# A change to a kernel

A Trainium2 kernel in raw Bass. Each change is traced through the code before it is run; then its result is given, and at the end why.

## The inputs

From the reference program:

~~~python
D_MODEL = 1024
BATCH = 1
SEQ = 256
DEPTH = 2
N_MIXERS = 2
N_META = 16
N_HEADS = 16
QK_NOPE_DIM = 64
QK_ROPE_DIM = 32
QK_HEAD_DIM = QK_NOPE_DIM + QK_ROPE_DIM
V_HEAD_DIM = 64
Q_LORA_RANK = 384
KV_LORA_RANK = 256
ROPE_THETA = 10000.0
Q_BLOCK = 128
POOL_WINDOWS = (2, 4, 8, 16)
N_POOL_GROUPS = len(POOL_WINDOWS)
POOL_GROUP_DIM = D_MODEL // N_POOL_GROUPS
D_FF = 2816
CONV_WIDTH = 3
NORM_EPS = 1e-6
N_MLA_LAYERS = len(range(0, DEPTH, N_MIXERS))
N_POOL_LAYERS = DEPTH - N_MLA_LAYERS
DEPTH_2 = 1
GLA_HEADS = 4
GLA_DK = 64
GLA_DV = 128
GLA_QK_DIM = GLA_HEADS * GLA_DK
GLA_V_DIM = GLA_HEADS * GLA_DV
GATE_RANK = 16
GATE_NORMALIZER = 16.0
CHUNK = 64
CONV_DIM = 512
IN_SPLITS = (GLA_QK_DIM, GLA_QK_DIM, GLA_V_DIM, GLA_V_DIM, GATE_RANK, CONV_DIM, CONV_DIM, CONV_DIM)
IN_DIM = sum(IN_SPLITS)
MIX_DIM = GLA_V_DIM + CONV_DIM
FFN_HIDDEN = int(math.ceil(8 * D_MODEL / 3 / 256) * 256)
PLE_DIM = 256
_drawn_inputs = setup_inputs
def setup_inputs(seed=0):
    out = dict(first_inputs(seed))
    for name, value in second_inputs(seed + 1).items():
        if name != "x":
            out[name + "_2"] = value
    return out
def setup_inputs(seed=0):
    import zlib
    import numpy as np
    out = dict(_drawn_inputs(seed))
    spreads = {}
    factors = {'ffn_conv_b': 4.541, 'b_gate_2': 7.221, 'gn_g_2': 7.096, 'ln2_g_2': 3.187, 'ln3_g_2': 8.0}
    for name, (base, spread) in spreads.items():
        noise = np.random.default_rng([zlib.crc32(name.encode()), seed]).standard_normal(out[name].shape)
        drawn = base * np.exp(spread * noise) if base else spread * noise
        out[name] = __import__('jax').numpy.asarray(drawn.astype(out[name].dtype))
    for name, factor in factors.items():
        out[name] = (out[name] * factor).astype(out[name].dtype)
    return out
~~~

## The kernel

This version passes the check below. Parts that the changes do not touch are left out, as marked.

~~~python
from contextlib import ExitStack
import numpy as np
import concourse.bass as bass
from concourse import mybir
F32 = mybir.dt.float32
F32R = mybir.dt.float32r
I32 = mybir.dt.int32
ALU = mybir.AluOpType
ACT = mybir.ActivationFunctionType
AX = mybir.AxisListType.X
LOOPED = ("e", "fpost0", "fpost1")
P = 128
D = 1024
# ... lines 14 to 19 stand in the diff
QR, KVR = 384, 256
QC, KC = QR // P, KVR // P
TQ = 96
QT = [(0, 96), (96, 96), (192, 80)]
TT = [(0, P), (P, P), (2 * P, T1 - 2 * P)]
# ... lines 25 to 27 left out
SCALE = float(NOPE + ROPE) ** -0.5
# ... lines 29 to 36 left out
NORM_BANK, R_BANK = 6, 7
# ... lines 38 to 66 left out
FIRST_UNIT, FIRST_BLOCK, UNITS, BLOCKS = {}, {}, [], []
for _name, _units, _tiles, _blocks, _eng in STREAM:
    FIRST_UNIT[_name], FIRST_BLOCK[_name] = len(UNITS), len(BLOCKS)
    for _u in range(_units):
        _n = len(UNITS)
        for _b in range(_blocks):
            BLOCKS.append(dict(unit=_n, eng=_eng, bank=(3 * (_n % 2) + _b) % 6,
                               freed=1 + sum(1 for x in BLOCKS if x["eng"] == _eng)))
        UNITS.append(dict(name=_name, u=_u, tiles=_tiles, first=len(BLOCKS) - _blocks, blocks=_blocks))
# ... lines 76 to 80 left out
class Steps:
    def __init__(self, engine, sem, marks):
        self.engine, self.sem, self.marks = engine, sem, marks
# ... lines 84 to 91 left out
    def step(self, name=None):
        self.n += 1
        if name is not None:
            self.marks[name] = (self.engine, self.n, self.label if self.i is not None else None)
        return self.sem, 1
    def now(self):
        return self.sem, self.n if self.i is None else self.i * self.stride + self.n
def program(nc, dram, marks, final):
    ctx = ExitStack()
    with ctx:
# ... lines 102 to 106 left out
        def done(name, i=None):
            engine, n, loop = marks.get(name, ("scalar", 1, None))
            stride = marks.get(("stride", engine, loop), 1)
            if final and name not in marks:
                raise KeyError(name)
            if isinstance(i, tuple):
                i, n = i[0], n - i[1] * stride
            return step_sems[engine], n if i is None else i * stride + n
        products = sem("products")
        high_parts, low_parts_v, low_parts_g = sem("high_parts"), sem("low_parts_v"), sem("low_parts_g")
        freed = {"v": sem("freed_v"), "a": sem("freed_a")}
# ... lines 118 to 123 left out
        out_written = sem("out_written")
# ... lines 125 to 129 left out
        ones = sb("ones", [P, P])
        h = sb("h", [P, DC, T1])
        m = sb("m", [P, DC, T1])
        uh = sb("u_high", [P, DC, T1], F32R)
        ul = sb("u_low", [P, DC, T1], F32R)
        acc = sb("acc", [P, 2, 3 * P])
        sq = sb("sq", [P, 2, 3 * P])
        rows = sb("r_rows", [P, T1])
        nx = sb("norm_x", [P, 8])
# ... lines 139 to 145 left out
        ur = sb("conv_in", [P, 2, 2 + T1])
        cv = sb("conv_out", [P, 2, T1])
        xf = sb("x_full", [P, T1])
        mla = ExitStack()
        Q = sb("q_heads", [96, NH, T1], stack=mla)
        K = sb("k_heads", [96, NH, T1], stack=mla)
        V = sb("v_tokens", [96, 3, D], stack=mla)
# ... lines 153 to 187 left out
        bank = [ctx.enter_context(nc.psum_tensor(f"bank{b}", [P, 512], F32)) for b in range(8)]
        def pcol(name, j=0, n=1):
            return par[:, bass.ds(PCOLS[name] + j, n)]
# ... lines 191 to 197 left out
        def _(sp):
# ... lines 199 to 207 left out
            for name, units, tiles, _, _ in STREAM:
                n0, cols, src = FIRST_UNIT[name], tiles * P, dram["w_" + name]
# ... lines 210 to 221 left out
                else:
                    with sp.Fori(0, units // 2) as i:
                        for k in range(2):
                            n = 2 * i + (n0 + k)
                            slot_free(n)
                            sp.dma_start(raw[(n0 + k) % 2][:, 0:cols], src[2 * i + k, :, :])\
                                .then_inc(loaded[(n0 + k) % 2], 16)
                if name == "down0":
                    sp.wait_ge(*done("att out 7 low"))
                    sp.dma_start(wm[:, :, :], dram["window_means"]).then_inc(tables_in, 16)
                if name == "down1":
                    sp.wait_ge(products, through(FIRST_UNIT["pool"]))
                    sp.dma_start(lmask[:, :, :], dram["lmask"]).then_inc(tables_in, 16)
                    sp.dma_start(wgu[:, :], dram["wgu"]).then_inc(tables_in, 16)
# ... lines 236 to 246 stand in the diff
            return (j, None) if j < 2 or j >= FC - 2 else (f"k{j % 2}", (j - 2) // 2)
        def up_turns(eng, S, l, turn):
            for j in range(2):
                turn(j, up_place(j), up_place(j - 1) if j else None)
            with eng.Fori(0, (FC - 4) // 2) as i:
                S.enter(f"up{l}", i)
                for k in range(2):
                    turn(2 * i + (2 + k), (f"k{k}", i), ("k0", i) if k else ("k1", (i, 1)))
                S.leave((FC - 4) // 2)
            for j in range(FC - 2, FC):
                turn(j, up_place(j), up_place(j - 1))
        @block.tensor
        def _(pe):
# ... lines 260 to 276 left out
            def unit(n, T, xs, chunk_ready=None, middle=None, i=None, order=None):
                U = UNITS[n]
# ... lines 279 to 283 left out
                for at, k in enumerate(order or range(kc)):
# ... lines 285 to 288 left out
                    for b in range(nb):
                        hi, lo = weights(n, k * nb + b)
                        last = three(bank[BLOCKS[U["first"] + b]["bank"]][:, 0:T], hi, lo,
                                     xs[0][:, k, 0:T], xs[1][:, k, 0:T], at == 0, at == kc - 1)
                        if at == kc - 1:
                            last.then_inc(products, 1)
            def blocks_in_turn(n, T, operands, kc):
                U = UNITS[n]
                parts_ready(n)
                for b in range(U["blocks"]):
                    bank_free(U["first"] + b)
                    for k in range(kc):
                        hi, lo = weights(n, k * U["blocks"] + b)
                        rhi, rlo = operands(b, k)
                        last = three(bank[BLOCKS[U["first"] + b]["bank"]][:, 0:T], hi, lo, rhi, rlo,
                                     k == 0, k == kc - 1)
# ... lines 305 to 318 stand in the diff
                for c, out in enumerate(outs):
                    last = nc.tensor.matmul(out, ones[:, :], diag[:, c * P:c * P + out.shape[1]], start=True, stop=True)
                last.then_inc(*S.step(f"{name} rows"))
            def token_rows(b, n, at=0):
                return [bank[b][:, at + i * P:at + min((i + 1) * P, n)] for i in range(-(-n // P))]
# ... lines 324 to 329 left out
            def squares(a, n):
                return [acc[:, a, i * P:(i + 1) * P] for i in range(-(-n // P))]
            def ffn_up(l, T, sums_name):
                n0 = FIRST_UNIT[f"up{l}"]
                us = (uh, ul)
                unit(n0, T, us, u_ready(sums_name))
                norm_sums(sums_name, f"{sums_name} acc {DC - 2}", squares(0, T), True)
                unit(n0 + 1, T, us, None, lambda: norm_rows(sums_name, token_rows(R_BANK, T)))
                with pe.Fori(0, (FC - 2) // 2) as i:
                    for k in range(2):
                        unit(n0 + 2 + k, T, us, i=i)
            def ffn_down(l, T):
                n0 = FIRST_UNIT[f"down{l}"]
                def x_ready(j):
                    k, i = up_place(j + 1 if l < 2 else j)
                    pe.wait_ge(*done(f"x high {l} {k}", i))
                    pe.wait_ge(*done(f"x low {l} {k}", i))
                unit(n0, T, (xh, xl), x_ready)
                unit(n0 + 1, T, (xh, xl))
                with pe.Fori(0, (DC - 2) // 2) as i:
                    for k in range(2):
                        unit(n0 + 2 + k, T, (xh, xl), i=i)
# ... lines 352 to 376 left out
            for half in range(2):
                for t, (q0, nq) in enumerate(QT):
# ... lines 379 to 381 left out
                    for k in range(KC):
# ... lines 383 to 386 left out
                        last = nc.tensor.matmul(out, ul[:, QC + k, toks], wh[n % 2][:, at],
# ... lines 388 to 392 left out
            for s in range(-1, NH + 2):
                if s + 1 < NH:
# ... lines 395 to 398 left out
                    for out, (q0, nq) in ((X[0:96, 0:96], QT[0]), (X[0:96, 96:288], QT[1]), (Y[0:80, 0:T1], QT[2])):
                        last = nc.tensor.matmul(out, Q[:, g, q0:q0 + nq], K[:, g, 0:q0 + nq], start=True, stop=True)
                    last.then_inc(*S.step(f"scores {g}"))
                if s >= 2:
# ... lines 403 to 409 left out
                    for c, (k0, nk) in enumerate(QT):
                        last = nc.tensor.matmul(o[:, k0:T1], V[0:nk, c, g * VD:(g + 1) * VD],
# ... lines 412 to 414 left out
                if 1 <= s <= NH:
# ... lines 416 to 421 left out
                    for out, t, c in ((bank[4][0:96, 0:96], 0, 0), (bank[4][0:96, 96:192], 1, 0),
# ... lines 423 to 425 left out
                        src = Pp[0:nq, g % 2, at[t] + 96 * c:at[t] + 96 * c + nk]
                        last = nc.tensor.transpose(out, src, ident[0:nq, 0:nq])
# ... lines 428 to 441 left out
            first = UNITS[n]["first"]
            parts_ready(n)
            for half in range(2):
                for t, (t0, nt_) in enumerate(TT):
                    b = first + half * len(TT) + t
                    bank_free(b)
                    for g in range(2 * half, 2 * half + 2):
                        out = bank[BLOCKS[b]["bank"]][0:nt_, (g % 2) * 256:(g % 2) * 256 + 256]
                        for k in range(2):
# ... lines 451 to 455 left out
                            last = nc.tensor.matmul(out, ul[:, 2 * g + k, toks], wh[n % 2][:, at],
                                                    start=False, stop=k == 1)
                    last.then_inc(products, 1)
# ... lines 459 to 461 left out
            for c in range(DC):
                half, g = c // 4, c // 2
                pe.wait_ge(freed["a"], BLOCKS[first + half * len(TT) + len(TT) - 1]["freed"])
                b = first + 2 * len(TT) + c
                bank_free(b)
                for t, (t0, nt_) in enumerate(TT):
                    last = nc.tensor.matmul(bank[BLOCKS[b]["bank"]][:, t0:T1], pz[0:nt_, t, c * P:(c + 1) * P],
                                            wm[0:nt_, g, WIN_AT[t]:WIN_AT[t] + T1 - t0],
                                            start=t == 0, stop=t == len(TT) - 1)
# ... lines 471 to 480 stand in the diff
                    pe.wait_ge(*done("gate inputs"))
                else:
                    pe.wait_ge(*done(f"level {l} q"))
                    pe.wait_ge(*done(f"level {l} k"))
                    pe.wait_ge(*done(f"level {LEVEL_BEFORE[l]} kept 1"))
                qs, ks = (gq, gk) if l == DIAGONAL else (ql, kl)
                for half in range(2):
                    part = slice(64 * half, 64 * half + 64)
                    for pair in range(2):
                        for i in range(2):
# ... lines 491 to 494 left out
                            last = nc.tensor.matmul(bank[6 + half][:, o:o + P],
# ... lines 496 to 507 left out
            for pair in range(2):
                last = nc.tensor.matmul(bank[6][:, pair * SEQ:(pair + 1) * SEQ], wgu[:, pair * P:(pair + 1) * P],
                                        glr[0:16, :], start=True, stop=True)
            last.then_inc(*S.step("gate logits"))
            for v in range(2):
                n = FIRST_UNIT["gin_v"] + v
                parts_ready(n)
                for t in range(2):
# ... lines 516 to 518 left out
                    for k in range(DC):
# ... lines 520 to 522 left out
                        last = nc.tensor.matmul(out, ul[:, k, toks], wh[n % 2][:, at], start=False, stop=k == DC - 1)
                    last.then_inc(products, 1)
            def gla_out():
                pe.wait_ge(*done(f"level {LEVEL_ORDER[8]} kept 1"))
                pe.wait_ge(freed["a"], BLOCKS[FIRST_BLOCK["gin_v"] + 3]["freed"])
                for head in range(GH):
# ... lines 529 to 535 left out
                    last = nc.tensor.matmul(o[:, at + P:at + 2 * P], gv[:, 1, ch],
# ... lines 537 to 578 left out
        def _(act):
            S = Steps("scalar", step_sems["scalar"], marks)
            def high(n, i=None, first=None, middle=None):
                cols, U = UNITS[n]["tiles"] * P, UNITS[n]
                at = 16 * (n // 2 + 1)
                act.wait_ge(loaded[n % 2], at if i is None else 16 * i + at)
                if n >= 2:
                    at = through(n - 2)
                    act.wait_ge(products, at if i is None else i * 2 * UNITS[n - 2]["blocks"] + at)
                split = first_half(n) if first else 0
                if first:
                    nc.scalar.activation(wh[n % 2][:, 0:split], raw[n % 2][:, 0:split], ACT.Copy).then_inc(*S.step(first))
                if middle:
                    middle()
                nc.scalar.activation(wh[n % 2][:, split:cols], raw[n % 2][:, split:cols], ACT.Copy).then_inc(high_parts, 1)
            def block_done(b, i=None, stride=0):
                act.wait_ge(products, b + 1 if i is None else i * stride + (b + 1))
            def square(name, c, src, T, sem_and_1, k=None, i=None):
                if i is not None and name != "e":
                    act.wait_ge(*done(f"{name} acc {k}", (i, 1)))
                elif i is not None:
                    pass
                elif c >= 2 and name in LOOPED:
                    act.wait_ge(*done(f"{name} acc {c % 2}", (DC - 4) // 2))
                elif c >= 2:
                    act.wait_ge(*done(f"{name} acc {c - 2}"))
                nc.scalar.activation(sq[:, (c if k is None else k) % 2, 0:T], src, ACT.Square).then_inc(*sem_and_1)
            def u_high(name, c, T, t0, gain, k=None, i=None):
                label = c if k is None else k
                if i is not None:
                    act.wait_ge(*done(f"{name} acc {k}", (i, 1)))
                nc.scalar.activation(uh[:, c, 0:T], h[:, c, t0:t0 + T], ACT.Copy, scale=pcol(gain, c))\
# ... lines 611 to 617 stand in the diff
                    block_done(b, i, stride)
                    nc.scalar.activation(sq[:, c % 2, 0:T1], src, ACT.Square, scale=scale)\
# ... lines 620 to 629 stand in the diff
                    act.wait_ge(*done(f"x full {l} {k}", i))
                    nc.scalar.activation(xh[:, j, 0:T], xf[:, 0:T], ACT.Copy).then_inc(*S.step(f"x high {l} {k}"))
                def turn(j, place, before):
# ... lines 633 to 646 stand in the diff
                        if before is not None:
                            x_high(place, j - 1)
                        act.wait_ge(*done(f"taps {l} 0 {k}", i))
                        nc.scalar.activation(cv[:, 0, 0:T], cv[:, 0, 0:T], ACT.Silu).then_inc(*S.step(f"silu {l} {k}"))
                    else:
                        x_high(place, j)
                def silu(n, i, k):
                    B = BLOCKS[UNITS[n]["first"]]
                    act.wait_ge(freed["v"], B["freed"] if i is None else 4 * i + B["freed"])
                    nc.scalar.activation(cv[:, 0, 0:T], ur[:, 0, 2:2 + T], ACT.Silu).then_inc(*S.step(f"silu {l} {k}"))
                nc.scalar.activation(warm[:, :], ident[:, 0:1], ACT.Silu).then_inc(*S.step())
                up_turns(act, S, l, turn)
                if conv:
                    x_high(up_place(FC), FC - 1)
            def ffn_down(l):
                n0, b0 = FIRST_UNIT[f"down{l}"], FIRST_BLOCK[f"down{l}"]
                with act.Fori(0, (DC - 2) // 2) as i:
                    S.enter(f"down{l}", i)
                    for k in range(2):
                        post(f"fpost{l}", 2 * i + k, n0 + k, b0 + k, f"ffn_post{l}", k, i, 2)
                        high(n0 + k + 2, i)
                    S.leave((DC - 2) // 2)
                for c in range(DC - 2, DC):
                    post(f"fpost{l}", c, n0 + c, b0 + c, f"ffn_post{l}")
                    high(n0 + c + 2)
# ... lines 672 to 704 left out
            def heads_out(name, dst):
                for b in range(8):
                    block_done(FIRST_BLOCK[name] + b)
                    src = bank[BLOCKS[FIRST_BLOCK[name] + b]["bank"]]
# ... lines 709 to 716 left out
            for s in range(NH + 4):
# ... lines 718 to 726 left out
                if s < NH:
                    act.wait_ge(*done(f"neg max {s}"))
                    X, Y = bank[s % 2], bank[2 + s % 2]
                    for t, src in enumerate((X[0:96, 0:96], X[0:96, 96:288], Y[0:80, 0:T1])):
                        nq, at, w = QT[t][1], (0, 96, 288)[t], src.shape[1]
                        step = S.step(f"exp {s}")
                        nc.scalar.activation(Pp[0:nq, s % 2, at:at + w], src, ACT.Exp, bias=nb[0:nq, s % 2, t:t + 1],
                                             scale=SCALE, accum_out=sm[0:nq, s % 2, t:t + 1]).then_inc(*step)
# ... lines 735 to 753 left out
            for half in range(2):
                for t, (t0, nt_) in enumerate(TT):
                    b = FIRST_BLOCK["pool"] + half * len(TT) + t
                    block_done(b)
                    nc.scalar.activation(pz[0:nt_, t, half * 512:(half + 1) * 512], bank[BLOCKS[b]["bank"]][0:nt_, :],
                                         ACT.Copy, scale=nr[0:nt_, t:t + 1]).then_inc(freed["a"], 1)
            act.wait_ge(*done("pool gains"))
            n = FIRST_UNIT["pool"]
            for b in range(8):
                post("post1", b, n, FIRST_BLOCK["pool"] + 2 * len(TT) + b, psg[:, b:b + 1], scale=pcol("pool_scale", b))
# ... lines 764 to 771 stand in the diff
                act.wait_ge(*done(f"g h {c}"))
                u_high("g", c, T, META, "ln1")
            n = FIRST_UNIT["gin_a"]
            high(n + 2)
# ... lines 776 to 778 left out
            act.wait_ge(*S.now())
# ... lines 780 to 818 left out
            for pair in range(2):
                src = bank[6 + pair][:, :]
# ... lines 821 to 845 left out
            for b in range(8):
                block_done(FIRST_BLOCK["pproj"] + b)
                nc.scalar.activation(m[:, b, 0:T], bank[BLOCKS[FIRST_BLOCK["pproj"] + b]["bank"]][:, 0:T], ACT.Copy)\
                    .then_inc(freed["a"], 1)
            high(FIRST_UNIT["pproj"] + 2)
            ffn_up(2, T, False)
            n0, b0 = FIRST_UNIT["down2"], FIRST_BLOCK["down2"]
            with act.Fori(0, (DC - 2) // 2) as i:
                S.enter("down2", i)
                for k in range(2):
                    high(n0 + k + 2, i)
                    act.wait_ge(freed["v"], 2 * i + BLOCKS[b0 + k]["freed"])
                    u_high("e", 2 * i + k, T, META, "ln3", k, i)
                S.leave((DC - 2) // 2)
            for c in range(DC - 2, DC):
                high(n0 + c + 2)
                act.wait_ge(freed["v"], BLOCKS[b0 + c]["freed"])
# ... lines 863 to 874 stand in the diff
        @block.vector
        def _(dve):
            S = Steps("vector", step_sems["vector"], marks)
            def low(n, i=None, first=None, middle=None):
                cols, split = vector_cols(n), 0
                if first:
                    split = first_half(n)
                    dve.wait_ge(*done(first, i))
                    nc.vector.tensor_tensor(wl[n % 2][:, 0:split], raw[n % 2][:, 0:split],
                                            wh[n % 2][:, 0:split].bitcast(F32), ALU.subtract).then_inc(*S.step())
                if middle:
                    middle()
                dve.wait_ge(high_parts, n + 1 if i is None else 2 * i + (n + 1))
                nc.vector.tensor_tensor(wl[n % 2][:, split:cols], raw[n % 2][:, split:cols],
                                        wh[n % 2][:, split:cols].bitcast(F32), ALU.subtract).then_inc(low_parts_v, 1)
            def block_done(b, i=None, stride=0):
                dve.wait_ge(products, b + 1 if i is None else i * stride + (b + 1))
            def u_low(name, c, T, t0, gain, k=None, i=None):
                label = c if k is None else k
                dve.wait_ge(*done(f"{name} u high {label}", i))
                nc.vector.scalar_tensor_tensor(ul[:, c, 0:T], h[:, c, t0:t0 + T], pcol(gain, c),
                                               uh[:, c, 0:T].bitcast(F32), ALU.mult, ALU.subtract)\
# ... lines 897 to 907 stand in the diff
                nc.vector.tensor_scalar(ax, x, GUESS_A * GUESS_A, None, ALU.mult).then_inc(*S.step())
                dve.wait_ge(*S.now())
                nc.vector.tensor_scalar(y.bitcast(I32), t.bitcast(I32), -1.0, float(GUESS), ALU.mult, ALU.add)\
                    .then_inc(*S.step())
                def times_y(by):
                    dve.wait_ge(*S.now())
                    nc.vector.tensor_tensor(t, y, y, ALU.mult).then_inc(*S.step())
                    dve.wait_ge(*S.now())
                    nc.vector.tensor_tensor(t, t, by, ALU.mult).then_inc(*S.step())
                    dve.wait_ge(*S.now())
                times_y(x)
                nc.vector.scalar_tensor_tensor(y, t, -GUESS_B, y, ALU.add, ALU.mult).then_inc(*S.step())
                times_y(ax)
                nc.vector.scalar_tensor_tensor(t, t, -10.0 / 3.0, t, ALU.add, ALU.mult).then_inc(*S.step())
                dve.wait_ge(*S.now())
                nc.vector.scalar_tensor_tensor(y, t, 5.0, y, ALU.add, ALU.mult).then_inc(*S.step())
                dve.wait_ge(*S.now())
                if name in ("a1", "g"):
                    nc.vector.tensor_scalar(nr[:, 0:n], y, -GUESS_A * 3.0 / 8.0, None, ALU.mult)\
                        .then_inc(*S.step(f"{name} 1/rms"))
                if name == "a1":
                    return
                for c in range(n):
                    step = S.step(f"{name} diagonal")
                    nc.vector.tensor_scalar(diag[:, c * P:(c + 1) * P], ident[:, :], ny[:, c:c + 1],
                                            -GUESS_A * 3.0 / 8.0, ALU.mult, ALU.mult).then_inc(*step)
            def one(T, a=0):
                return [(a, a + -(-T // P), 1.0 / D)]
            def keep_rows(name, T):
                dve.wait_ge(*done(f"{name} rows"))
                nc.vector.tensor_copy(rows[:, 0:T], bank[R_BANK][:, 0:T]).then_inc(*S.step())
                dve.wait_ge(*S.now())
            def scaled(out, b, sem_and_1, T, i=None, stride=0):
                block_done(b, i, stride)
                nc.vector.tensor_tensor(out, bank[BLOCKS[b]["bank"]][:, 0:T], rows[:, 0:T], ALU.mult)\
                    .then_inc(*sem_and_1)
# ... lines 944 to 965 stand in the diff
                    dve.wait_ge(*S.now())
                    value = cv[:, 1, 0:T] if conv else ur[:, 1, 2:2 + T]
                    nc.vector.tensor_tensor(xf[:, 0:T], cv[:, 0, 0:T], value, ALU.mult)\
                        .then_inc(*S.step(f"x full {l} {k}"))
# ... lines 970 to 972 left out
                    nc.vector.tensor_tensor(xl[:, j, 0:T], xf[:, 0:T], xh[:, j, 0:T].bitcast(F32), ALU.subtract)\
                        .then_inc(*S.step(f"x low {l} {k}"))
                def turn(j, place, before):
                    k, i = place
# ... lines 977 to 988 stand in the diff
                                    dve.wait_ge(*done(f"tap 2 {l} {hf} {k}", i))
# ... lines 990 to 996 stand in the diff
                    else:
# ... lines 998 to 1004 stand in the diff
                    x_full(up_place(FC), up_place(FC - 1))
                    x_low(up_place(FC), FC - 1)
            def ffn_down_lows(l):
                n0 = FIRST_UNIT[f"down{l}"]
                with dve.Fori(0, (DC - 2) // 2) as i:
                    for k in range(2):
                        low(n0 + k + 2, i)
                low(n0 + DC)
            nc.vector.memset(ones[:, :], 1.0).then_inc(*S.step())
            nc.vector.memset(ur[:, :, :], 0.0).then_inc(*S.step())
            nc.vector.memset(mx[:, :, :], 0.0).then_inc(*S.step())
            nc.vector.memset(sm[:, :, :], 1.0).then_inc(*S.step())
            nc.vector.memset(sq[:, :, :], 0.0).then_inc(*S.step())
# ... lines 1018 to 1054 left out
                nc.vector.tensor_tensor(dst[:, :], bank[BLOCKS[b + hf]["bank"]][:, 0:T1], ropeR[:, hf, :], ALU.mult)\
# ... lines 1056 to 1066 left out
                    nc.vector.tensor_tensor(dst[:, :], bank[BLOCKS[b + hf]["bank"]][:, 0:T1], rope[:, hf, :], ALU.mult)\
# ... lines 1068 to 1080 left out
                    nc.vector.tensor_copy(V[0:nq, t, half * 512:(half + 1) * 512], bank[BLOCKS[b]["bank"]][0:nq, :])\
                        .then_inc(freed["v"], 1)
            for s in range(NH + 4):
# ... lines 1084 to 1107 left out
                if 1 <= s <= NH:
# ... lines 1109 to 1112 left out
                    for t, w in enumerate((96, 192, T1)):
                        nq, at = QT[t][1], (0, 96, 288)[t]
                        step = S.step(f"probs {g}")
                        nc.vector.tensor_scalar(Pp[0:nq, p, at:at + w], Pp[0:nq, p, at:at + w], rc[0:nq, p, t:t + 1],
                                                None, ALU.mult).then_inc(*step)
# ... lines 1118 to 1121 left out
                                            ALU.subtract).then_inc(*S.step(f"att out {pair} low"))
            for u in range(3):
                low(FIRST_UNIT["wo"] + u + 2)
            add_post("post0", "f0", "ffn_pre0", T1, 0, FIRST_UNIT["wo"] + 5)
            ffn_up(0, T1, True, "f0")
# ... lines 1127 to 1134 stand in the diff
            norm("g", one(T))
            keep_rows("g", T)
            n, b = FIRST_UNIT["gin_a"], FIRST_BLOCK["gin_a"]
            scaled(glr[:, :], b, (freed["v"], 1), T)
            for pair in range(2):
                block_done(b + 1 + pair)
                nc.vector.scalar_tensor_tensor(gq[:, pair * T:(pair + 1) * T], bank[BLOCKS[b + 1 + pair]["bank"]][:, 0:T],
                                               float(GDK) ** -0.5, rows[:, 0:T], ALU.mult, ALU.mult)\
                    .then_inc(freed["v"], 1)
# ... lines 1144 to 1247 left out
                        nc.vector.scalar_tensor_tensor(o, o, pcol("gn"), m[:, head, 0:T], ALU.mult, ALU.mult)\
# ... lines 1249 to 1267 left out
                nc.vector.tensor_tensor(h[:, c, META:T1], h[:, c, META:T1], bank[BLOCKS[b]["bank"]][:, 0:T], ALU.add)\
# ... lines 1269 to 1282 left out
            n0, b0 = FIRST_UNIT["down2"], FIRST_BLOCK["down2"]
            with dve.Fori(0, (DC - 2) // 2) as i:
                S.enter("down2", i)
                for k in range(2):
                    add_block(2 * i + k, b0 + k, i, 2)
                    low(n0 + k + 2, i)
                    u_low("e", 2 * i + k, T, META, "ln3", k, i)
                S.leave((DC - 2) // 2)
            for c in range(DC - 2, DC):
                add_block(c, b0 + c)
# ... lines 1293 to 1304 stand in the diff
                    dve.wait_ge(*done(f"ple gate {c}"))
                    nc.vector.tensor_tensor(cv[:, b, 0:T], cv[:, b, 0:T], m[:, c, 0:T], ALU.mult).then_inc(*S.step())
                    dve.wait_ge(*S.now())
                    nc.vector.tensor_tensor(h[:, c, META:T1], h[:, c, META:T1], cv[:, b, 0:T], ALU.add)\
                        .then_inc(*S.step(f"out h {c}"))
                dve.wait_ge(*S.now())
            norm("out", one(T))
            dve.wait_ge(*done("out rows"))
            for c in range(DC):
                nc.vector.scalar_tensor_tensor(m[:, c, 0:T], h[:, c, META:T1], pcol("lnf", c), bank[R_BANK][:, 0:T],
                                               ALU.mult, ALU.mult).then_inc(*S.step(f"final {c}"))
        @block.gpsimd
        def _(pool):
            S = Steps("pool", step_sems["pool"], marks)
            def low(n, i=None):
                at = slice(vector_cols(n), UNITS[n]["tiles"] * P)
                pool.wait_ge(high_parts, n + 1 if i is None else 2 * i + (n + 1))
                nc.gpsimd.tensor_tensor(wl[n % 2][:, at], raw[n % 2][:, at], wh[n % 2][:, at].bitcast(F32),
                                        ALU.subtract).then_inc(low_parts_g, 1)
            def clear(after, T=T1):
                pool.wait_ge(*done(f"{after} sums"))
                nc.gpsimd.memset(acc[:, 0, 0:T], 0.0).then_inc(*S.step())
            def add_square(name, c, T, ready, a=0, k=None):
                label = c if k is None else k
                pool.wait_ge(*ready)
                pool.wait_ge(*S.now())
                step = S.step(f"{name} acc {label}")
                nc.gpsimd.tensor_tensor(acc[:, a, 0:T], acc[:, a, 0:T], sq[:, label % 2, 0:T], ALU.add).then_inc(*step)
            def up_lows(l):
                n0 = FIRST_UNIT[f"up{l}"]
                with pool.Fori(0, (FC - 2) // 2) as i:
                    for k in range(2):
# ... lines 1337 to 1353 stand in the diff
                add_square("a0", c, T1, done(f"a0 sq {c}"))
            low(0)
            low(1)
            clear("a0")
            low(2)
            for j in range(QC + KC):
                pool.wait_ge(*done(f"latent sq {j}"))
                pool.wait_ge(*S.now())
                step = S.step("kv squares" if j == QC + KC - 1 else f"latent acc {j}")
                a = 0 if j < QC else 1
                nc.gpsimd.tensor_tensor(acc[:, a, 0:T1], acc[:, a, 0:T1], sq[:, j % 2, 0:T1], ALU.add).then_inc(*step)
# ... lines 1365 to 1367 left out
            for u in range(4):
                for c in range(2 * u, min(2 * u + 2, DC - 1)):
                    add_square("post0", c, T1, done(f"post0 sq {c}"))
                low(FIRST_UNIT["wo"] + u + 2)
            clear("post0")
            for c in range(DC - 1):
# ... lines 1374 to 1380 stand in the diff
            clear("a1")
            for b in range(DC - 1):
                add_square("post1", b, T1, done(f"post1 sq {b}"))
# ... lines 1384 to 1393 stand in the diff
                add_square("g", c, T, done(f"g sq {c}"))
            for n in range(FIRST_UNIT["gin_a"] + 2, FIRST_UNIT["gin_c"] + 6):
                low(n)
            clear("g")
            for u in range(4):
                low(FIRST_UNIT["wout"] + u + 2)
                for c in range(2 * u, min(2 * u + 2, DC - 1)):
                    add_square("f2", c, T, done(f"f2 sq {c}"))
# ... lines 1402 to 1404 left out
            n0 = FIRST_UNIT["down2"]
# ... lines 1406 to 1425 left out
def _layout(x):
# ... lines 1427 to 1452 left out
    for l, up, down in ((0, f("ffn_w_up")[0], f("ffn_w_down")[0]), (1, f("ffn_w_up")[1], f("ffn_w_down")[1]),
                        (2, f("w_gate_upffn_2")[0], f("w_down_2")[0])):
# ... lines 1455 to 1462 left out
    conv = [np.r_[o[6] + j * P:o[6] + (j + 1) * P, o[7] + j * P:o[7] + (j + 1) * P, o[5] + j * P:o[5] + (j + 1) * P]
# ... lines 1464 to 1473 left out
    par.update(q_norm=f("mla_q_norm")[0], kv_norm=f("mla_kv_norm")[0], pool_scale=f("pool_scale")[0],
               ln1=f("ln1_g_2")[0], ln2=f("ln2_g_2")[0], ln3=f("ln3_g_2")[0], lnf=f("lnf_g_2"),
               b_gate=f("b_gate_2")[0], conv2=f("conv_w_2")[0], gn=f("gn_g_2")[0])
# ... lines 1477 to 1490 left out
        for i, (t0, n) in enumerate(TT):
# ... lines 1492 to 1503 left out
    for final in (False, True):
        nc = bacc.Bacc("TRN2", target_bir_lowering=False, num_devices=1)
        dram = {name: nc.dram_tensor(f"{name}_dram", a.shape, mybir.dt.from_np(a.dtype), kind="ExternalInput").ap()
                for name, a in arrays.items()}
# ... lines 1508 to 1512 left out
~~~

## The check

Each version is built for the chip and then run in the instruction-level simulator with its race detector on. The run must end, and the outputs must be finite and agree with the reference within bounds. A version can fail by a data race, a semaphore race, a deadlock, NaN or inf, wrong values, a read of memory that it has not written, or a refusal by the build. The simulator fills memory that was never written with NaN and refuses most reads of bytes that still belong to an earlier tile. The race detector takes semaphore waits and drains, with what follows from them, as order. Queue order serves between TensorE's matmuls and transposes, except in the row-tile case below; on another engine it does not order a compute instruction's write after an earlier compute instruction's read, whatever the distance. It also counts as data races, when nothing orders them, two engines on one PSUM bank and 32-partition quadrant, reads included; two matmuls from different row tiles of one tiling mode into one bank and quadrant; and two Pool instructions in which different Q7 cores both read or both write the same 16 partitions, the cores being counted from each operand's start partition. A wait on an engine's compute instruction covers its earlier compute instructions. Most reads of SBUF or PSUM bytes last written under another tensor's name are refused, padding included.

## Change 1, to the kernel above

~~~diff
--- before.py
+++ after.py
@@ -14,6 +14,7 @@
 DC = D // P
 META, SEQ = 16, 256
 T1 = META + SEQ
+HISTORY = 2
 FF = 2816
 FC = FF // P
 NH, NOPE, ROPE, VD = 16, 64, 32, 64
@@ -236,11 +237,10 @@
                 if name == "wout":
                     sp.wait_ge(*done("conv y low 3"))
                     sp.dma_start(cv[:, :, 0:SEQ], dram["p_t"]).then_inc(p_in, 16)
-            for c in range(2):
-                sp.wait_ge(*done(f"final {4 * c + 3}"))
-                sp.dma_start(dram["out"][:, 4 * c:4 * c + 4, :], m[:, 4 * c:4 * c + 4, 0:SEQ])\
-                    .then_inc(out_written, 16)
-            sp.wait_ge(out_written, 32)
+            for c in range(0, DC, 2):
+                sp.wait_ge(*done(f"final {c + 1}"))
+                sp.dma_start(dram["out"][:, c:c + 2, :], m[:, c:c + 2, 0:SEQ]).then_inc(out_written, 16)
+            sp.wait_ge(out_written, 16 * DC // 2)
         def first_half(n):
             return vector_cols(n) // P // 2 * P
         def up_place(j):
@@ -305,14 +305,13 @@
                     last.then_inc(products, 1)
             def norm_sums(name, after, squares, last_chunk=False):
                 pe.wait_ge(*done(after))
+                for c, x in enumerate(squares):
+                    last = nc.tensor.matmul(bank[NORM_BANK][:, c:c + 1], x, ones[:, 0:1], start=True, stop=True)
                 if last_chunk:
                     pe.wait_ge(*done(f"{name} sq {DC - 1}"))
-                for c, x in enumerate(squares):
-                    out = bank[NORM_BANK][:, c:c + 1]
-                    last = nc.tensor.matmul(out, x, ones[:, 0:1], start=True, stop=not last_chunk)
-                    if last_chunk:
-                        x = sq[:, (DC - 1) % 2, c * P:(c + 1) * P]
-                        last = nc.tensor.matmul(out, x, ones[:, 0:1], start=False, stop=True)
+                    for c in range(len(squares)):
+                        last = nc.tensor.matmul(bank[NORM_BANK][:, 8 + c:9 + c], sq[:, (DC - 1) % 2, c * P:(c + 1) * P],
+                                                ones[:, 0:1], start=True, stop=True)
                 last.then_inc(*S.step(f"{name} sums"))
             def norm_rows(name, outs):
                 pe.wait_ge(*done(f"{name} diagonal"))
@@ -471,10 +470,10 @@
                 last.then_inc(products, 1)
             norm_sums("post1", f"post1 acc {DC - 2}", squares(0, T1), True)
             norm_rows("post1", token_rows(R_BANK, T1))
-            ffn_up(1, T1, "f1")
-            ffn_down(1, T1)
-            norm_sums("fpost1", f"fpost1 acc {DC - 2}", squares(0, T1), True)
-            norm_rows("fpost1", token_rows(R_BANK, T1))
+            ffn_up(1, SEQ + HISTORY, "f1")
+            ffn_down(1, SEQ)
+            norm_sums("fpost1", f"fpost1 acc {DC - 2}", squares(0, SEQ), True)
+            norm_rows("fpost1", token_rows(R_BANK, SEQ))
             def level(l):
                 if l == DIAGONAL:
                     pe.wait_ge(freed["v"], BLOCKS[FIRST_BLOCK["gin_k"] + 1]["freed"])
@@ -611,7 +610,8 @@
                     .then_inc(*S.step(f"{name} u high {label}"))
                 square(name, c, h[:, c, t0:t0 + T], T, S.step(f"{name} sq {label}"), k, i)
             def post(name, c, n, b, gain, k=None, i=None, stride=0, scale=None):
-                src = bank[BLOCKS[b]["bank"]][:, 0:T1]
+                T = SEQ if name == "fpost1" else T1
+                src = bank[BLOCKS[b]["bank"]][:, 0:T]
                 if scale is not None:
                     if c >= 2:
                         act.wait_ge(*done(f"{name} acc {c - 2}"))
@@ -620,10 +620,10 @@
                         .then_inc(*S.step(f"{name} sq {c}"))
                 else:
                     block_done(b, i, stride)
-                    square(name, c, src, T1, S.step(f"{name} sq {c if k is None else k}"), k, i)
-                nc.scalar.activation(m[:, c, :], src, ACT.Copy,
+                    square(name, c, src, T, S.step(f"{name} sq {c if k is None else k}"), k, i)
+                nc.scalar.activation(m[:, c, 0:T], src, ACT.Copy,
                                      scale=gain if scale is not None else pcol(gain, c)).then_inc(freed["a"], 1)
-            def ffn_up(l, T, conv):
+            def ffn_up(l, T, conv, skip=0):
                 n0, b0 = FIRST_UNIT[f"up{l}"], FIRST_BLOCK[f"up{l}"]
                 def x_high(turn_, j):
                     k, i = turn_
@@ -633,14 +633,16 @@
                     k, i = place
                     n = n0 + (j if i is None else 2 + int(k[1]))
                     U = UNITS[n]
-                    high(n + 2, i, f"first high {l} {k}", middle=None if conv else lambda: silu(n, i, k))
+                    high(n + 2, i, f"first high {l} {k}", middle=None if conv or k == 0 else lambda: silu(n, i, k))
+                    if not conv and k == 0:
+                        silu(n, i, k)
                     if conv:
                         if before is not None:
                             act.wait_ge(*done(f"x full {l} {k}", i))
                         for hf in range(2):
                             B = BLOCKS[U["first"] + hf]
                             act.wait_ge(freed["v"], B["freed"] if i is None else 4 * i + B["freed"])
-                            nc.scalar.activation(cv[:, hf, 0:T], ur[:, hf, 2:2 + T], ACT.Identity,
+                            nc.scalar.activation(cv[:, hf, 0:T], ur[:, hf, 2 + skip:2 + skip + T], ACT.Identity,
                                                  bias=pcol(f"cb{l}", hf * FC + j),
                                                  scale=pcol(f"cw{l}", (2 * 2 + hf) * FC + j))\
                                 .then_inc(*S.step(f"tap 2 {l} {hf} {k}"))
@@ -764,8 +766,8 @@
             high(n + 2)
             for c in range(DC):
                 act.wait_ge(*done(f"f1 h {c}"))
-                u_high("f1", c, T1, 0, "ffn_pre1")
-            ffn_up(1, T1, True)
+                u_high("f1", c, SEQ + HISTORY, META - HISTORY, "ffn_pre1")
+            ffn_up(1, SEQ, True, HISTORY)
             ffn_down(1)
             T = SEQ
             for c in range(DC):
@@ -863,12 +865,12 @@
                 u_high("e", c, T, META, "ln3")
             for u in range(4):
                 n = FIRST_UNIT["pgate"] + u
+                if n + 2 < len(UNITS):
+                    high(n + 2)
                 for b in range(2):
                     c = 2 * u + b
                     act.wait_ge(freed["v"], BLOCKS[FIRST_BLOCK["pgate"] + c]["freed"])
                     nc.scalar.activation(cv[:, b, 0:T], cv[:, b, 0:T], ACT.Sigmoid).then_inc(*S.step(f"ple gate {c}"))
-                if n + 2 < len(UNITS):
-                    high(n + 2)
                 for c in range(2 * u, 2 * u + 2):
                     act.wait_ge(*done(f"out h {c}"))
                     square("out", c, h[:, c, META:T1], T, S.step(f"out sq {c}"))
@@ -897,11 +899,16 @@
                     .then_inc(*S.step(f"{name} u low {label}"))
             def norm(name, slices):
                 n = slices[-1][1]
+                parts = name not in ("c", "gn")
                 dve.wait_ge(*done(f"{name} sums"))
                 for c0, c1, inv in slices:
                     nc.vector.tensor_scalar(nx[:, c0:c1], bank[NORM_BANK][:, c0:c1], inv, EPS, ALU.mult, ALU.add)\
                         .then_inc(*S.step())
                 dve.wait_ge(*S.now())
+                if parts:
+                    nc.vector.scalar_tensor_tensor(nx[:, 0:n], bank[NORM_BANK][:, 8:8 + n], slices[0][2], nx[:, 0:n],
+                                                   ALU.mult, ALU.add).then_inc(*S.step())
+                    dve.wait_ge(*S.now())
                 x, ax, t, y = nx[:, 0:n], nh[:, 0:n], nt[:, 0:n], ny[:, 0:n]
                 nc.vector.tensor_scalar(t.bitcast(I32), x.bitcast(I32), 1, None, ALU.arith_shift_right)\
                     .then_inc(*S.step())
@@ -944,22 +951,30 @@
             def freed_wait(b, i=None):
                 dve.wait_ge(freed["v"], BLOCKS[b]["freed"] if i is None else 4 * i + BLOCKS[b]["freed"])
             def add_post(name, nxt, gain, T, t0, unit):
-                norm(name, one(T1))
+                Tm = SEQ if name == "fpost1" else T1
+                norm(name, one(Tm))
                 low(unit)
                 dve.wait_ge(*done(f"{name} rows"))
+                def scale(c):
+                    nc.vector.tensor_tensor(m[:, c, 0:Tm], m[:, c, 0:Tm], bank[R_BANK][:, 0:Tm], ALU.mult)\
+                        .then_inc(*S.step(f"{name} normed {c}"))
+                scale(0)
                 for c in range(DC + 1):
+                    if c == 1:
+                        u_low(nxt, 0, T, t0, gain)
                     if c < DC:
-                        nc.vector.tensor_tensor(m[:, c, :], m[:, c, :], bank[R_BANK][:, 0:T1], ALU.mult)\
-                            .then_inc(*S.step())
-                        dve.wait_ge(*S.now())
-                        nc.vector.tensor_tensor(h[:, c, :], h[:, c, :], m[:, c, :], ALU.add)\
+                        dve.wait_ge(*done(f"{name} normed {c}"))
+                        nc.vector.tensor_tensor(h[:, c, T1 - Tm:T1], h[:, c, T1 - Tm:T1], m[:, c, 0:Tm], ALU.add)\
                             .then_inc(*S.step(f"{nxt} h {c}"))
-                    if c >= 1:
+                    if c + 1 < DC:
+                        scale(c + 1)
+                    if c > 1:
                         u_low(nxt, c - 1, T, t0, gain)
-            def ffn_up(l, T, conv, name):
-                n0 = FIRST_UNIT[f"up{l}"]
-                norm(name, one(T))
-                keep_rows(name, T)
+            def ffn_up(l, T, conv, name, skip=0):
+                n0, T_in = FIRST_UNIT[f"up{l}"], T + skip
+                norm(name, one(T_in))
+                low(n0 + 2, None, f"first high {l} 0")
+                keep_rows(name, T_in)
                 def x_full(place, of):
                     k, i = place
                     dve.wait_ge(*done(f"silu {l} {of[0]}", of[1]))
@@ -977,12 +992,13 @@
                     n = n0 + (j if i is None else 2 + int(k[1]))
                     b = UNITS[n]["first"]
                     dve.wait_ge(*S.now())
-                    scaled(ur[:, 0, 2:2 + T], b, (freed["v"], 1), T, i, 4)
-                    scaled(ur[:, 1, 2:2 + T], b + 1, (freed["v"], 1), T, i, 4)
+                    scaled(ur[:, 0, 2:2 + T_in], b, (freed["v"], 1), T_in, i, 4)
+                    scaled(ur[:, 1, 2:2 + T_in], b + 1, (freed["v"], 1), T_in, i, 4)
                     if conv:
                         if before is not None:
                             x_full(place, before)
-                        low(n + 2, i, f"first high {l} {k}")
+                        if k != 0:
+                            low(n + 2, i, f"first high {l} {k}")
                         for tap in (1, 0):
                             for hf in range(2):
                                 if tap == 1:
@@ -990,7 +1006,7 @@
                                 elif hf == 0:
                                     dve.wait_ge(*S.now())
                                 nc.vector.scalar_tensor_tensor(
-                                    cv[:, hf, 0:T], ur[:, hf, tap:tap + T], pcol(f"cw{l}", (tap * 2 + hf) * FC + j),
+                                    cv[:, hf, 0:T], ur[:, hf, skip + tap:skip + tap + T], pcol(f"cw{l}", (tap * 2 + hf) * FC + j),
                                     cv[:, hf, 0:T], ALU.mult, ALU.add).then_inc(*S.step(f"taps {l} {hf} {k}"))
                         if before is not None:
                             x_low(place, j - 1)
@@ -998,7 +1014,10 @@
                         def full():
                             freed_wait(b + 1, i)
                             x_full(place, place)
-                        low(n + 2, i, f"first high {l} {k}", full)
+                        if k == 0:
+                            full()
+                        else:
+                            low(n + 2, i, f"first high {l} {k}", full)
                         x_low(place, j)
                 up_turns(dve, S, l, turn)
                 if conv:
@@ -1127,8 +1146,8 @@
             ffn_down_lows(0)
             add_post("fpost0", "a1", "mix_pre1", T1, 0, FIRST_UNIT["down0"] + DC + 1)
             norm("a1", one(T1))
-            add_post("post1", "f1", "ffn_pre1", T1, 0, FIRST_UNIT["pool"] + 2)
-            ffn_up(1, T1, True, "f1")
+            add_post("post1", "f1", "ffn_pre1", SEQ + HISTORY, META - HISTORY, FIRST_UNIT["pool"] + 2)
+            ffn_up(1, SEQ, True, "f1", HISTORY)
             ffn_down_lows(1)
             T = SEQ
             add_post("fpost1", "g", "ln1", T, META, FIRST_UNIT["down1"] + DC + 1)
@@ -1293,12 +1312,13 @@
                 low(n0 + c + 2)
                 u_low("e", c, T, META, "ln3")
             norm("e", one(T))
+            low(FIRST_UNIT["pgate"] + 2)
             keep_rows("e", T)
             for u in range(4):
                 n = FIRST_UNIT["pgate"] + u
                 for b in range(2):
                     scaled(cv[:, b, 0:T], FIRST_BLOCK["pgate"] + 2 * u + b, (freed["v"], 1), T)
-                if n + 2 < len(UNITS):
+                if u == 1:
                     low(n + 2)
                 for b in range(2):
                     c = 2 * u + b
@@ -1337,17 +1357,17 @@
                         low(n0 + k + 2, i)
                 for j in range(FC - 2, FC):
                     low(n0 + j + 2)
-            def down(l):
+            def down(l, T):
                 n0, b0, name = FIRST_UNIT[f"down{l}"], FIRST_BLOCK[f"down{l}"], f"fpost{l}"
                 with pool.Fori(0, (DC - 2) // 2) as i:
                     S.enter(f"down{l}", i)
                     for k in range(2):
-                        add_square(name, 2 * i + k, T1, done(f"{name} sq {k}", i), k=k)
+                        add_square(name, 2 * i + k, T, done(f"{name} sq {k}", i), k=k)
                         low(n0 + k + 2, i)
                     S.leave((DC - 2) // 2)
                 for c in range(DC - 2, DC):
                     if c < DC - 1:
-                        add_square(name, c, T1, done(f"{name} sq {c}"))
+                        add_square(name, c, T, done(f"{name} sq {c}"))
                     low(n0 + c + 2)
             pool.wait_ge(*done("constants"))
             for c in range(DC - 1):
@@ -1374,7 +1394,7 @@
                 add_square("f0", c, T1, done(f"f0 sq {c}"))
             up_lows(0)
             clear("f0")
-            down(0)
+            down(0, T1)
             clear("fpost0")
             for c in range(DC - 1):
                 add_square("a1", c, T1, done(f"a1 sq {c}"))
@@ -1384,10 +1404,10 @@
             low(FIRST_UNIT["pool"] + 2)
             clear("post1")
             for c in range(DC - 1):
-                add_square("f1", c, T1, done(f"f1 sq {c}"))
+                add_square("f1", c, SEQ + HISTORY, done(f"f1 sq {c}"))
             up_lows(1)
             clear("f1")
-            down(1)
+            down(1, SEQ)
             T = SEQ
             clear("fpost1")
             for c in range(DC - 1):
~~~

### Trace

1. Hunks in order.
 - `HISTORY = 2` is new.
 - SP sends the output in four DMAs and waits `out_written` at 16*8//2 = 64.
 - `norm_sums` puts the last chunk's sums in bank 6, columns 8 and up, instead of accumulating them.
 - PE layer 1 uses 258 columns up and 256 down.
 - ACT `post` uses 256 for fpost1. ACT `ffn_up` takes `skip`, and turn 0 runs `high` before `silu`. `u_high` f1 reads `h` from column 14. The pgate `high` moves ahead of the sigmoids.
 - DVE `norm` adds the second part. `add_post` is software-pipelined. `ffn_up` hoists `low(n0 + 2)`. Conv taps shift by `skip`. The pgate lows move.
 - Pool `add_square` widths become 258 and 256.

2. Output DMAs. c = 0, 2, 4, 6 wait for `final 1`, `3`, `5`, `7` and send `m[:, c:c+2, 0:256]`. DVE's later writes go to other chunks. Four increments of 16 make 64, and the only wait is for the whole 64, so no partial count is relied on.

3. `norm_sums`. Do the new matmuls damage the first sums? Each is `start=True, stop=True` on its own column. The Trainium skill's PSUM page says `first_mm` clears bits, not data, over the bank, and nothing accumulates here any more. Columns 0..2 keep their values and columns 8..10 take the second part. `nx` holds 8 columns, so `n` is at most 8 and the ranges cannot overlap. PE now reads `acc` after `acc 6` and reads `sq[:, 1]` only after `sq 7`. `sums` sits on the last matmul, so `clear` still follows all `acc` reads.

4. `norm`. The first `tensor_scalar` gives a*inv + EPS. After `S.now()`, `scalar_tensor_tensor` computes b*inv + nx: one PSUM input, one SBUF input, which is legal. `S.now()` follows again. Are columns 8 and up written for every name other than "c" and "gn"? The printed calls for post1, fpost1 and `ffn_up` pass True. Pool's a0, post0, a1, g and f2 loops stop at DC-1, which agrees with a separate last chunk. The PE calls for a0, post0, fpost0, a1, g, e and out are left out and are not guessed at. `slices[0][2]` is 1/D for `one`.

5. Could PE write bank 6 during the second DVE read? `BLOCKS` banks are taken `% 6`, so units use 0..5. `norm_rows` waits for the diagonal, which comes after both reads, and writes bank 7 at the printed calls.

6. Width 258. `one(258)` covers three columns and `squares(0, 258)` gives three slices. The third reads `sq` columns 256..383: 256 and 257 are new. 258..271 hold post1's squares, written with T1 columns, and the rest comes from `memset(sq, 0.0)`. For `acc`, `clear("post1")` zeroes through 271. The stale columns only affect rows for tokens past 258. `token_rows(R_BANK, 258)` writes widths 128, 128, 2, and `keep_rows` copies 0:258. No unwritten row is consumed.

7. Convolution alignment. `uh` and `ul` column j holds token 14+j; `ur[:, :, 2:260]` therefore holds tokens 14..271. Output t: tap 2 reads column 4+t (token 16+t), tap 1 column 3+t (15+t), tap 0 column 2+t (14+t). At t = 255 tap 2 reads column 259, the last written. Those are the three causal inputs, so the values agree.

8. Down 1. `xh` and `xl` 0:256 feed banks 0:256. `post` reads that width and writes `m[:, c, 0:256]`. `add_post` adds into `h[:, c, 16:272]`, so token 16+t meets column t. Meta tokens stay without this update; the printed later uses of `h` begin at META. PE, DVE and Pool all use 256 for fpost1.

9. `add_post` order.
 - Start: `scale(0)`.
 - c = 0: wait `normed 0`, add h 0, `scale(1)`.
 - c = 1: `u_low` 0, wait `normed 1`, add h 1, `scale(2)`.
 - c = 4: add h 4, `scale(5)`, `u_low` 3.
 - c = 7: add h 7, `u_low` 6.
 - c = 8: `u_low` 7.

 Every chunk occurs once. Does `u_low(0)` stall ahead of h 1? It waits for ACT's u high 0, which needs only h 0. ACT's square c waits on Pool's acc c-2, which depends on earlier squares. No cycle forms.

10. Does `scale(7)` see ACT's copy of `m` chunk 7? The copy follows the square, so `rows` does not cover it. `low(unit)` comes first and waits for `high(n0 + c + 2)` with c = 7, which is down + DC + 1, issued after the copy; that wait covers ACT's earlier work. For post1, `high(n + 2)` likewise follows the `post` loop.

11. Hoisted `low(n0 + 2)`. It waits for "first high l 0", issued in ACT's turn 0. That `high` waits `through(n0)`, and PE runs unit n0 before `norm_sums`, needing neither rows nor anything later from DVE. `wl[n0 % 2]` is free by the same wait, carried through ACT. Turn 0 then skips the call: conv has `if k != 0`, the other branch calls `full()`. In-loop places are "k0" and "k1", so only j = 0 matches. `low_parts_v` still rises in unit order, 2, 3, 4 and so on.

12. Non-conv turn 0. With `silu` still as the `middle` of `high`, DVE would wait on `high` before `scaled` and deadlock. ACT now finishes `high` first, then `silu` waits `freed["v"]`, which DVE raises after `low`, `keep_rows` and `scaled`. `full()` waits for silu. The chain runs one way.

13. pgate. ACT `high(pgate + 2)` waits for unit pgate, which needs no sigmoid; all e squares precede it, so DVE's `norm("e")` can finish and then `low(pgate + 2)`. At u = 1 both engines do pgate + 3; DVE has freed unit 1's blocks with its two `scaled` calls before `low`, and ACT's `high` waits only on products. The `n + 2 < len(UNITS)` guard stops ACT at u = 2, provided pgate's four units end the stream. Is `cv[:, 1]` overwritten while the last `out h` add reads it? `dve.wait_ge(*S.now())` at the end of each u closes that.

14. Weighing. No printed line gives a race, a cycle or a wrong value. The riskiest new access is the read of `bank[NORM_BANK][:, 8:8 + n]`, closed at the printed calls by the `True` argument and the `sums` wait; the left-out calls keep some doubt. Next is the hoisted `low`, closed by ACT's `through(n - 2)`. The forecast is a pass.

Verdict before the run: it passes the check (chance of passing: 84 in 100).

### Result

The version passed the check.

## Why change 1 passed

A near version failed with a data race:

~~~text
PsumBankConflict: PSUM bank conflict (core 0): DVE READ(bank6) and the earlier PE WRITE(bank6) both use PSUM bank 6, partitions 0-31, and nothing orders them: the earlier instruction is PE instruction #78 and engine DVE is only synchronized with PE instructions through #75.
Prior Instruction I-500 :  PE Matmult out=[dt.float32@bank6_set+10:[[512, 128], [1, 1]]] in=[dt.float32@ones_set:[[128, 128], [1, 1]], dt.float32@sq_set+640:[[768, 128], [1, 128]]] start_tensor_calc=True stop_tensor_calc=True tile_size=(128, 128) tile_position=(0, 0)  update:S[tensor_steps]++1
[cut]
~~~

From that version to this one (the hunks that bear on the fault; 4 others are left out):

~~~diff
--- before.py
+++ after.py
@@ -309,5 +309,4 @@
                     last = nc.tensor.matmul(bank[NORM_BANK][:, c:c + 1], x, ones[:, 0:1], start=True, stop=True)
                 if last_chunk:
-                    last.then_inc(*S.step(f"{name} first sums"))
                     pe.wait_ge(*done(f"{name} sq {DC - 1}"))
                     for c in range(len(squares)):
@@ -900,5 +901,5 @@
                 n = slices[-1][1]
                 parts = name not in ("c", "gn")
-                dve.wait_ge(*done(f"{name} first sums" if parts else f"{name} sums"))
+                dve.wait_ge(*done(f"{name} sums"))
                 for c0, c1, inv in slices:
                     nc.vector.tensor_scalar(nx[:, c0:c1], bank[NORM_BANK][:, c0:c1], inv, EPS, ALU.mult, ALU.add)\
@@ -906,5 +907,4 @@
                 dve.wait_ge(*S.now())
                 if parts:
-                    dve.wait_ge(*done(f"{name} sums"))
                     nc.vector.scalar_tensor_tensor(nx[:, 0:n], bank[NORM_BANK][:, 8:8 + n], slices[0][2], nx[:, 0:n],
                                                    ALU.mult, ALU.add).then_inc(*S.step())
~~~

The easiest place to break is bank 6 in `norm`. `norm_sums` now writes columns `c` and then, after `sq {DC - 1}`, columns `8 + c` of the same bank and the same partitions. DVE's first `tensor_scalar` reads only the first columns, so an early read looks harmless.

This version keeps one signal, `last.then_inc(*S.step(f"{name} sums"))`, on the last matmul, and `dve.wait_ge(*done(f"{name} sums"))` stands before both DVE reads. No matmul of that `norm_sums` call can then be in flight beside them.

The near version signalled `first sums` before the second group, and DVE read on that signal. Its message shows this: a DVE read of bank 6 against PE instruction #78, whose output is `bank6_set+10` (column `8 + 2`) and whose input is `sq_set+640` (384 + 256: slot 1, third slice). DVE was synchronized only through #75, three matmuls earlier. The columns differ, yet the bank and quadrant are shared. That rule is in the message, and the Trainium skill's PSUM page says the same: guard by bank and quadrant, not by address.

The four other hunks between the two versions are not printed; the message names only this read and this write.

On a chip. No chip run of this version is shown, and a pass in the simulator leaves that open.

The trace in hindsight. The forecast was right. Steps 3 to 5 decided it: `sums` sits on the last matmul and both DVE reads follow its wait. The trace tested for damaged values and for a later PE write. Its step 14 named the `sums` wait, but never said that a read of columns 0 to 2 during the second group would itself be a bank conflict, so the key rule is only half stated.

Recounted and holding: 4*16 = 64; tap columns up to 259 at t = 255; stale `sq` columns 258 to 271; `scale(5)` at c = 4.

One clause is false as written: step 13 says that ACT's `high` waits only on `products`, but `high` first waits on `loaded[n % 2]`, which SP's weight DMA raises. The pass shows that this wait closes no cycle. Step 4 left the a0, post0, fpost0, a1, g, e and out calls on PE open, and step 13 rested on the proviso that pgate ends the stream; the pass settles these for the simulator.

To carry over. When a PSUM accumulation is split into two column groups of one bank, check that the reader waits for the last matmul into that bank and quadrant, not only for the columns it reads, or that the later matmuls wait for the reader.
